# A change to a kernel

A Trainium2 kernel in raw Bass. Each change is traced through the code before it is run; then its result is given, and at the end why.

## The inputs

From the reference program:

~~~python
D_MODEL = 1024
BATCH = 1
SEQ = 512
DEPTH = 1
DEC_BATCH = 8
DEC_SEQ = 1
PAST_LEN = 2048
PAGE_SIZE = 128
MLA_HEADS = 8
D_NOPE = 128
D_ROPE = 64
D_QK = D_NOPE + D_ROPE
D_V = 128
D_LATENT = 512
ROPE_THETA = 10000.0
Q_BLOCK = 128
D_INNER = 2 * D_MODEL
SSM_HEADDIM = 64
SSM_HEADS = D_INNER // SSM_HEADDIM
SSM_GROUPS = 4
D_STATE = 128
CONV_W = 4
CONV_DIM = D_INNER + 2 * SSM_GROUPS * D_STATE
SSD_CHUNK = 128
PEER_HEADS = 8
N_KEYS = 128
N_EXPERTS = N_KEYS * N_KEYS
D_KEY = 256
PEER_TOPK = 16
TOK_BLOCK = 128
N_ADA = 6
EPS = 1e-6
IN_SPLITS = (MLA_HEADS * D_QK, D_LATENT, D_ROPE, D_INNER, CONV_DIM, SSM_HEADS, D_MODEL, D_MODEL)
IN_DIM = sum(IN_SPLITS)
IN_OFFSETS = tuple(int(v) for v in np.cumsum(IN_SPLITS)[:-1])
kernel_name = "hybrid_mla_ssd_peer_adaln_step"
~~~

The reference program's inputs, by name, type and shape:

~~~text
x_prompt: float32 [1, 512, 1024]
x_sample: float32 [8, 1, 1024]
c_prompt: float32 [1, 1024]
c_sample: float32 [8, 1024]
cache_ckv: float32 [1, 160, 128, 512]
cache_kpe: float32 [1, 160, 128, 64]
page_table: int32 [8, 16]
state_conv: float32 [1, 8, 3, 3072]
state_ssm: float32 [1, 8, 32, 64, 128]
w_ada: float32 [1, 1024, 6144]
b_ada: float32 [1, 6144]
g_mix: float32 [1, 1024]
w_in: float32 [1, 1024, 9312]
g_q: float32 [1, 192]
g_ckv: float32 [1, 512]
w_uk: float32 [1, 512, 8, 128]
w_uv: float32 [1, 512, 8, 128]
g_k: float32 [1, 192]
conv_w: float32 [1, 4, 3072]
conv_b: float32 [1, 3072]
dt_bias: float32 [1, 32]
a_log: float32 [1, 32]
d_skip: float32 [1, 32]
g_ssm: float32 [1, 2048]
w_br_a: float32 [1, 1024, 1024]
w_br_b: float32 [1, 2048, 1024]
w_out: float32 [1, 1024, 1024]
g_ffn: float32 [1, 1024]
peer_wq: float32 [1, 1024, 2048]
peer_keys1: float32 [1, 8, 128, 128]
peer_keys2: float32 [1, 8, 128, 128]
peer_u: float32 [1, 16384, 1024]
peer_v: float32 [1, 16384, 1024]
~~~

## The kernel

This version passes the check below. Parts that the changes do not touch are left out, as marked.

~~~python
from contextlib import ExitStack, contextmanager
import numpy as np
import concourse.bass as bass
from concourse import mybir
F32 = mybir.dt.float32
I32 = mybir.dt.int32
F32R = mybir.dt.float32r
U32 = mybir.dt.uint32
ALU = mybir.AluOpType
ACT = mybir.ActivationFunctionType
X = mybir.AxisListType.X
P = 128
D = 1024
KD = D // P
TP = 512
TS = 8
T = TP + TS
TT = TP // P
H = 8
NOPE, ROPE, DV, LAT = 128, 64, 128, 512
DQK = NOPE + ROPE
KL = LAT // P
PAST, PAGE = 2048, 128
NT = PAST // PAGE
DI, HD, SH, G, N = 2048, 64, 32, 4, 128
KI = DI // P
CD = DI + 2 * G * N
KC = CD // P
CW = 4
PH, NK, DK, TK = 8, 128, 256, 16
SL = PH * TK
IN = H * DQK + LAT + ROPE + DI + CD + SH + 2 * D
EPS = 1e-6
HALF = T // 2
NEG = -1e30
C_Q, C_CKV, C_KPE, C_Z, C_XBC, C_DT, C_GA, C_GB = 0, 12, 16, 17, 33, 57, 58, 66
class Chain:
    def __init__(self, eng, sem):
        self.eng, self.sem, self.n = eng, sem, 0
# ... lines 40 to 43 left out
class Mem:
    def __init__(self, nc, ctx, tag):
        self.nc, self.ctx, self.tag = nc, ctx, tag
    def sb(self, name, shape, dt=F32):
        return self.ctx.enter_context(self.nc.sbuf_tensor(f"{self.tag}_{name}", shape, dt))
    def ps(self, name, shape, dt=F32):
        return self.ctx.enter_context(self.nc.psum_tensor(f"{self.tag}_{name}", shape, dt))
    def sem(self, name):
        return self.nc.alloc_semaphore(f"{self.tag}_{name}")
@contextmanager
def own_semaphores(nc):
    before = nc.snapshot_sems()
# ... lines 56 to 60 left out
def constants(nc, K):
    with ExitStack() as ctx:
        m = Mem(nc, ctx, "cst")
        filled, made = m.sem("filled"), m.sem("made")
        block = ctx.enter_context(nc.Block())
        @block.gpsimd
        def _(pool):
            for tile, value in ((K["ident"], 0.0), (K["ones"], 1.0), (K["bias"], 0.0), (K["keep"], 1.0),
                                (K["swap"], 0.0), (K["last"], 0.0), (K["eps"], EPS)):
                pool.memset(tile[:], value).then_inc(filled, 1)
            pool.wait_ge(filled, 7)
            pool.affine_select(out=K["ident"][:, :], in_=K["ident"][:, :], compare_op=ALU.not_equal, fill=1.0,
                               base=0, pattern=[[-1, P]], channel_multiplier=1).then_inc(made, 1)
            pool.affine_select(out=K["bias"][:, :], in_=K["bias"][:, :], compare_op=ALU.is_ge, fill=NEG,
                               base=0, pattern=[[-1, P]], channel_multiplier=1).then_inc(made, 1)
            pool.affine_select(out=K["keep"][:, :], in_=K["keep"][:, :], compare_op=ALU.is_ge, fill=0.0,
                               base=0, pattern=[[1, P]], channel_multiplier=-1).then_inc(made, 1)
            pool.affine_select(out=K["swap"][:, :], in_=K["swap"][:, :], compare_op=ALU.not_equal, fill=-1.0,
                               base=-ROPE // 2, pattern=[[-1, ROPE]], channel_multiplier=1).then_inc(made, 1)
            pool.affine_select(out=K["last"][:, :], in_=K["last"][:, :], compare_op=ALU.not_equal, fill=1.0,
                               base=-TS, pattern=[[0, P]], channel_multiplier=1).then_inc(made, 1)
            pool.wait_ge(made, 5)
            pool.affine_select(out=K["swap"][:, :], in_=K["swap"][:, :], compare_op=ALU.not_equal, fill=1.0,
                               base=ROPE // 2, pattern=[[-1, ROPE]], channel_multiplier=1).then_inc(made, 1)
            pool.wait_ge(made, 6)
def head_channels(nc, K):
    with ExitStack() as ctx:
        m = Mem(nc, ctx, "hch")
        made = m.sem("made")
        block = ctx.enter_context(nc.Block())
        @block.gpsimd
        def _(pool):
            pool.memset(K["spread"][:, :], 1.0).then_inc(made, 1)
            pool.wait_ge(made, 1)
            pool.affine_select(out=K["spread"][:, :], in_=K["spread"][:, :], compare_op=ALU.is_ge, fill=0.0,
                               base=0, pattern=[[1, DI]], channel_multiplier=-HD).then_inc(made, 1)
# ... lines 97 to 126 stand in the diff
            for k in range(KD):
# ... lines 128 to 150 stand in the diff
    NA = len(tiles)
    halves = isinstance(outT, tuple)
    with ExitStack() as ctx:
        m = Mem(nc, ctx, tag)
        gain_bc = m.sb("gain", [P, D])
        mul_p, add_p, mul_s = m.sb("mul_p", [P, D]), m.sb("add_p", [P, D]), m.sb("mul_s", [TS, D])
        squares = m.sb("squares", [P, D])
        ss, ms, rms, rstd = (m.sb(n, [P, NA]) for n in ("ss", "ms", "rms", "rstd"))
        psB = m.ps("psB", [P, 4, 512])
        psT = m.ps("psT", [P, 2, 4, P])
        x_in, gain_in, spread = m.sem("x_in"), m.sem("gain_in"), m.sem("spread")
        summed, meaned, rooted = m.sem("summed"), m.sem("meaned"), m.sem("rooted")
        rounded = m.sem("rounded")
        normed, turned, copied, chain = m.sem("normed"), m.sem("turned"), m.sem("copied"), m.sem("chain")
        stats = [(P, slice(0, NP))] * prompt + [(TS, slice(NP, NA))] * samples
        block = ctx.enter_context(nc.Block())
        @block.sync
        def _(sp):
            sp.dma_start(gain_bc[:, :], gain.to_broadcast([P, D])).then_inc(gain_in, 16)
            for dst, src in load:
                sp.dma_start(dst, src).then_inc(x_in, 16)
        @block.scalar
        def _(act):
            act.wait_ge(x_in, 16 * len(load)) if load else None
            for t, n in enumerate(tiles):
                if t:
                    act.wait_ge(summed, t)
                act.activation(squares[0:n, :], x[0:n, t, :], ACT.Square, accum_out=ss[0:n, t:t + 1]).then_inc(summed, 1)
# ... lines 179 to 181 left out
            for j in range(2 * NA if halves else 0):
                t, c = j // 2, j % 2
                act.wait_ge(turned, j + 1)
                act.activation(outT[0][:, 4 * c:4 * c + 4, t * P:t * P + tiles[t]], psT[:, j % 2, :, 0:tiles[t]], ACT.Copy).then_inc(rounded, 1)
        @block.tensor
        def _(pe):
# ... lines 188 to 191 left out
            last.then_inc(spread, 1)
# ... lines 193 to 203 left out
        def _(dve):
# ... lines 205 to 210 left out
            dve.scalar_tensor_tensor(mul_s[:, :], K["ada"][0:TS, scale_at:scale_at + D], 1.0, gain_bc[0:TS, :],
                                     ALU.add, ALU.mult)
# ... lines 213 to 218 left out
            def copy(j):
                t, c = j // 2, j % 2
                n = tiles[t]
                place = (slice(None), slice(4 * c, 4 * c + 4), slice(t * P, t * P + n))
                if halves:
                    lower(dve, outT[0][place], outT[1][place], psT[:, j % 2, :, 0:n], rounded, copied, j + 1)
                else:
                    dve.wait_ge(turned, j + 1)
                    dve.tensor_copy(outT[place], psT[:, j % 2, :, 0:n]).then_inc(copied, 1)
# ... lines 228 to 246 left out
    for c, at in list(enumerate(columns))[first:end]:
# ... lines 248 to 265 left out
class Steps:
    def __init__(self, eng, sem, n, turn):
        self.eng, self.sem, self.size, self.base, self.n = eng, sem, n, turn * n, 0
    def __call__(self, ins):
        self.n += 1
        ins.then_inc(self.sem, 1)
        self.eng.wait_ge(self.sem, self.base + self.n)
    def full(self):
        assert self.n == self.size, self.n
def latents(nc, A, K, M, proj, outs):
    with ExitStack() as ctx:
        m = Mem(nc, ctx, "lat")
        raw, sq = m.sb("raw", [P, KL, T]), m.sb("sq", [P, KL, T])
        rstd, turned = m.sb("rstd", [P, 2, HALF]), m.sb("turned", [ROPE, 2, HALF])
# ... lines 280 to 282 left out
        psT, psK = m.ps("psT", [P, 2, 512]), m.ps("psK", [P, 2, 512])
        raw_in, squared, summed, swapped = m.sem("raw_in"), m.sem("squared"), m.sem("summed"), m.sem("swapped")
        rooted, ready, chain = m.sem("rooted"), m.sem("ready"), m.sem("chain")
        moved, copied = m.sem("moved"), m.sem("copied")
        stored = [m.sem(f"stored{b}") for b in range(2)]
        block = ctx.enter_context(nc.Block())
        flat = proj.rearrange("c p t -> (c p) t")
        halves = lambda ap: ap.rearrange("p (s t) -> p s t", s=2)
# ... lines 291 to 307 left out
        def _(act):
            act.wait_ge(raw_in, 80)
            act.activation(sq[:, :, :], raw[:, :, :], ACT.Square).then_inc(squared, 1)
            act.wait_ge(summed, 1)
            act.activation(rstd[:, :, :], psN[:, :, 0:HALF], ACT.Sqrt, scale=1.0 / LAT, bias=K["eps"][:, :]).then_inc(rooted, 1)
            act.wait_ge(ready, 1)
            act.activation(M["kpe_sq"][:, :], M["kpeT"][:, :], ACT.Square).then_inc(rooted, 1)
# ... lines 315 to 358 left out
def prompt_attention(nc, A, K, M, proj, oT):
    with ExitStack() as ctx:
# ... lines 361 to 363 left out
        turned, sq_n, sq_r = m.sb("turned", [ROPE, T]), m.sb("sq_n", [P, T]), m.sb("sq_r", [ROPE, T])
# ... lines 365 to 368 left out
        top, shift, total, share = (m.sb(n, [P, TT]) for n in ("top", "shift", "total", "share"))
        bank = [m.ps(f"bank{b}", [P, 512]) for b in range(8)]
        psV, psT, psO = bank[4], bank[5:7], bank[7]
        gq_n, gq_r, gk_n, gk_r = m.sb("gq_n", [P, 1]), m.sb("gq_r", [ROPE, 1]), m.sb("gk_n", [P, 1]), m.sb("gk_r", [ROPE, 1])
        gains_in, chain = m.sem("gains_in"), m.sem("chain")
# ... lines 374 to 379 left out
        block = ctx.enter_context(nc.Block())
        q_view = proj.rearrange("c p t -> (c p) t")
        @block.sync
        def _(sp):
            for tile, src in ((gq_n, A["g_q"][0, 0:NOPE]), (gq_r, A["g_q"][0, NOPE:DQK]),
                              (gk_n, A["g_k"][0, 0:NOPE]), (gk_r, A["g_k"][0, NOPE:DQK])):
                sp.dma_start(tile[:, :], src.rearrange("(p a) -> p a", a=1)).then_inc(gains_in, 16)
            for h in range(H):
                b = h % 2
                if h >= 2:
                    sp.wait_ge(head_done[b], h // 2)
                sp.dma_start(q_n[:, b, :], q_view[h * DQK:h * DQK + NOPE, :]).then_inc(head_in[b], 16)
                sp.dma_start(q_r[:, b, :], q_view[h * DQK + NOPE:(h + 1) * DQK, :]).then_inc(head_in[b], 16)
                sp.dma_start(w_uk[:, b], A["w_uk"].rearrange("l (k p) h d -> p (l k) (h d)", p=P)[:, :, h * NOPE:(h + 1) * NOPE]).then_inc(head_in[b], 16)
                sp.dma_start(w_uv[:, b], A["w_uv"].rearrange("l (k p) h d -> p (l k) (h d)", p=P)[:, :, h * DV:(h + 1) * DV]).then_inc(head_in[b], 16)
# ... lines 395 to 536 left out
                    then(dve.tensor_tensor(bank[q][:, w - P:w], bank[q][:, w - P:w], K["bias"][:, :], ALU.add))
# ... lines 538 to 558 left out
LAST = CW - 1 + TS
def convolution(nc, A, K, S, h_hi, h_lo, proj, outs):
    with ExitStack() as ctx:
# ... lines 562 to 568 left out
        rows_out = m.sb("rows_out", [LAST, 2, 512])
        ps, psP, psR = m.ps("ps", [P, 2, 2, 512]), m.ps("psP", [P, 2, 512]), m.ps("psR", [LAST, 2, 512])
        w_in = [m.sem(f"w_in{b}") for b in range(2)]
        rounded, lowered, multiplied, drained = (m.sem(n) for n in ("rounded", "lowered", "multiplied", "drained"))
        held_in, padded, turned, placed = m.sem("held_in"), m.sem("padded"), m.sem("turned"), m.sem("placed")
        began, summed, done, chain = m.sem("began"), m.sem("summed"), m.sem("done"), m.sem("chain")
        rows_stored = [m.sem(f"rows_stored{b}") for b in range(2)]
        rows_turned, rows_copied, stored = m.sem("rows_turned"), m.sem("rows_copied"), m.sem("stored")
        block = ctx.enter_context(nc.Block())
        PC = KC // 2
        w_view = A["w_in"].rearrange("l (k p) n -> p (l k) n", p=P)
        AT_KPE, AT_XBC, AT_DT = H * DQK + LAT, IN - 2 * D - SH - CD, IN - 2 * D - SH
        columns = chunks_from(AT_XBC, KC) + [AT_DT, AT_KPE]
        @block.sync
        def _(sp):
            weights_in(sp, w, w_view, w_in, lowered, columns, 0, 2)
            sp.dma_start(held[0:NR, :], A["state_conv"].rearrange("l b w c -> (l b w) c")).then_inc(held_in, 16)
            sp.dma_start(held[NR:NR + CW, :], A["conv_w"].rearrange("l w c -> (l w) c")).then_inc(held_in, 16)
            sp.dma_start(held[NR + CW:NP, :], A["conv_b"]).then_inc(held_in, 16)
            weights_in(sp, w, w_view, w_in, lowered, columns, 2, KC + 2)
            sp.dma_start(outs["conv_s"][0, :, 0:CW - 2, :], A["state_conv"][0, :, 1:CW - 1, :]).then_inc(stored, 16)
            sp.wait_ge(drained, KC + 2)
            sp.dma_start(proj[C_KPE], y[:, 0, :]).then_inc(stored, 16)
            sp.wait_ge(stored, 32)
        @block.gpsimd
        def _(pool):
            pool.memset(raw[:, :, 0:CW - 1], 0.0).then_inc(padded, 1)
            for c in range(KC + 2):
                round_weights(pool, w, w_hi, w_in, multiplied, rounded, c)
# ... lines 598 to 681 left out
def prompt_scan(nc, A, K, S, h_hi, h_lo, proj, acs_dram, outs):
    HP = SH // G
    GATES = 2 * D // P
    EACH = GATES // TT
    with ExitStack() as ctx:
# ... lines 687 to 689 left out
        ps = m.ps("ps", [P, 2, 2, 512])
        w_in = [m.sem(f"w_in{b}") for b in range(2)]
        out_stored = [m.sem(f"out_stored{b}") for b in range(2)]
        rounded, lowered, multiplied, drained = (m.sem(n) for n in ("rounded", "lowered", "multiplied", "drained"))
        w_view = A["w_in"].rearrange("l (k p) n -> p (l k) n", p=P)
# ... lines 695 to 700 left out
        bank = [m.ps(f"bank{b}", [P, 512]) for b in range(4)]
        read_in, turned, copied, cb_made = m.sem("read_in"), m.sem("turned"), m.sem("copied"), m.sem("cb_made")
        cb_masked, seg_made, decayed, exped, weighted = (m.sem(n) for n in ("cb_masked", "seg_made", "decayed", "exped", "weighted"))
        ce_made, x_weighted, summed, y_done, grown, state_done = (m.sem(n) for n in ("ce_made", "x_weighted", "summed", "y_done", "grown", "state_done"))
        end_exped, end_in, chain = m.sem("end_exped"), m.sem("end_in"), m.sem("chain")
        out_turned, out_copied = m.sem("out_turned"), m.sem("out_copied")
        stored = [m.sem(f"stored{b}") for b in range(2)]
        block = ctx.enter_context(nc.Block())
        acs_all = acs_dram.rearrange("(a h) t -> a h t", a=1)
        heads_of = lambda ap, g: ap[:, g * HP:(g + 1) * HP, :]
        TOKENS, CB, Y, GROWTH, USES = 0, 5, 6, 10, 14
# ... lines 712 to 726 left out
        def _(sp):
            columns = chunks_from(IN - 2 * D, GATES)
            weights_in(sp, w, w_view, w_in, lowered, columns, 0, 2)
            sp.dma_start(ce[:, :, :], acs_all[:, :, 0:P].to_broadcast([P, SH, P])).then_inc(read_in, 16)
            weights_in(sp, w, w_view, w_in, lowered, columns, 2, GATES)
            for q in range(4):
                sp.wait_ge(out_copied, q + 1)
                sp.dma_start(outs["ssm_p"][0, 0].rearrange("(k a) p n -> (a p) k n", a=2)[:, 4 * q:4 * q + 4, :],
                             state_out[:, q % 2, :].rearrange("p (k n) -> p k n", k=4)).then_inc(stored[q % 2], 16)
            sp.wait_ge(stored[0], 32)
            sp.wait_ge(stored[1], 32)
        @block.gpsimd
        def _(pool):
            for n in range(GATES):
                round_weights(pool, w, w_hi, w_in, multiplied, rounded, n)
# ... lines 742 to 887 left out
def sample_scan(nc, A, K, S, h_hi, h_lo, proj, acs_dram, outs):
    ORDER = 9
    with ExitStack() as ctx:
# ... lines 891 to 893 left out
        ps = m.ps("ps", [P, 2, 2, 512])
        w_in = [m.sem(f"w_in{b}") for b in range(2)]
        out_stored = [m.sem(f"out_stored{b}") for b in range(2)]
        rounded, lowered, multiplied, drained = (m.sem(n) for n in ("rounded", "lowered", "multiplied", "drained"))
        w_view = A["w_in"].rearrange("l (k p) n -> p (l k) n", p=P)
        CHUNKS = list(range(C_Q, C_KPE)) + list(range(C_Z, C_XBC))
        columns = chunks_from(0, C_KPE) + chunks_from(H * DQK + LAT + ROPE, KI)
        bias, a_log = m.sb("bias", [SH, 1]), m.sb("a_log", [SH, 1])
        psT = m.ps("psT", [P, 2, TT, SH])
        loaded, biased, magnitude, exped, a_made, ready = (m.sem(n) for n in ("loaded", "biased", "magnitude", "exped", "a_made", "ready"))
        turned, acs_stored, chain = m.sem("turned"), m.sem("acs_stored"), m.sem("chain")
        NB = 2
        st, tmp = m.sb("st", [P, NB, KI, N]), m.sb("tmp", [P, KI, N])
        NR_ = 2 * TS + 1
        rates_in, rates, dtx = m.sb("rates_in", [SH, NR_]), m.sb("rates", [P, KI, NR_]), m.sb("dtx", [P, KI, TS])
        y = m.sb("y", [P, KI, TS])
        psS, psB = m.ps("psS", [P, KI, NR_]), m.ps("psB", [P, 2, 512])
# ... lines 911 to 916 left out
        set_, spread, widened, bc_made, decayed, updated, summed, dtx_made = (m.sem(n) for n in (
            "set", "spread", "widened", "bc_made", "decayed", "updated", "summed", "dtx_made"))
        block = ctx.enter_context(nc.Block())
# ... lines 920 to 924 left out
        def _(sp):
            weights_in(sp, w, w_view, w_in, lowered, columns, 0, 2)
            sp.dma_start(bias[:, :], A["dt_bias"].rearrange("l h -> h l")).then_inc(loaded, 16)
            sp.dma_start(a_log[:, :], A["a_log"].rearrange("l h -> h l")).then_inc(loaded, 16)
            sp.dma_start(rates_in[:, 2 * TS:], A["d_skip"].rearrange("l h -> h l")).then_inc(loaded, 16)
            weights_in(sp, w, w_view, w_in, lowered, columns, 2, len(CHUNKS))
# ... lines 931 to 998 left out
        def _(dve):
# ... lines 1000 to 1039 left out
            for b in range(TS):
                at = {seq: c for c, seq in sequence_at.items()}[b]
# ... lines 1042 to 1064 left out
def gated_norm(nc, A, K, S, proj):
    with ExitStack() as ctx:
# ... lines 1067 to 1070 left out
        ps = m.ps("ps", [P, 2, 512])
        z_in = [m.sem(f"z_in{b}") for b in range(NB)]
        gated, silued, squared, added, rooted, chain = (m.sem(n) for n in ("gated", "silued", "squared", "added", "rooted", "chain"))
        gain_in = m.sem("gain_in")
        block = ctx.enter_context(nc.Block())
        @block.sync
        def _(sp):
            sp.dma_start(S["g_ssm"][:, :], A["g_ssm"].rearrange("l (k p) -> p (l k)", p=P), allow_slow_non_contiguous=True).then_inc(gain_in, 16)
            for k in range(KI):
                if k >= NB:
                    sp.wait_ge(gated, k - NB + 1)
                sp.dma_start(z[:, k % NB, :], proj[C_Z + k]).then_inc(z_in[k % NB], 16)
        @block.scalar
        def _(act):
            for k in range(KI + 1):
# ... lines 1086 to 1088 left out
                if k:
                    act.wait_ge(gated, k)
                    if k > NB:
                        act.wait_ge(added, k - NB)
                    act.activation(sq[:, (k - 1) % NB, :], S["x"][:, k - 1, :], ACT.Square).then_inc(squared, 1)
            act.wait_ge(added, KI)
            act.activation(rstd[:, :, :], ps[:, :, 0:HALF], ACT.Sqrt, scale=1.0 / DI, bias=K["eps"][:, :]).then_inc(rooted, 1)
        @block.tensor
        def _(pe):
            for k in range(KI):
                pe.wait_ge(squared, k + 1)
                for s in range(2):
                    last = pe.matmul(ps[:, s, 0:HALF], K["ones"][:, :], sq[:, k % NB, s * HALF:(s + 1) * HALF],
                                     start=(k == 0), stop=(k == KI - 1))
                last.then_inc(added, 1)
        @block.vector
        def _(dve):
            then = Chain(dve, chain)
            for k in range(KI):
                dve.wait_ge(silued, k + 1)
                dve.tensor_tensor(S["x"][:, k, :], S["x"][:, k, :], z[:, k % NB, :], ALU.mult).then_inc(gated, 1)
            dve.wait_ge(rooted, 1)
            then(dve.reciprocal(rstd[:, :, :], rstd[:, :, :]))
            dve.wait_ge(gain_in, 16)
            for k in range(KI):
                v = S["x"][:, k, :].rearrange("p (s t) -> p s t", s=2)
# ... lines 1115 to 1194 stand in the diff
                    pe.wait_ge(used, t - 1)
                for c in range(2):
                    for k in range(KD):
                        last = pe.matmul(ps[:, t % 2, c, :], mT[:, k, t * P:(t + 1) * P], w[:, k, c * 512:(c + 1) * 512], start=(k == 0), stop=(k == KD - 1))
                last.then_inc(summed, 1)
# ... lines 1200 to 1207 stand in the diff
                flat = ps[:, t % 2].rearrange("p c n -> p (c n)")
                then(dve.tensor_tensor(flat, flat, gate[:, :], ALU.mult))
                dve.tensor_tensor(x1[:, t, :], x1[:, t, :], flat, ALU.add).then_inc(used, 1)
GS = 4
UR, VR, NPG = 4, 8, 24
LAG, BEHIND = 6, 2
PAGE_LAG = 5
FIRST_PAGE, PAGE_SPAN = 40, 384
PE_EVERY = 8
UNITS, PARTS = TT * PH, 16
NSLOT, EXTRA = TT * SL, TK // 2
PAGES = TS * NT
QW = H
WX = QW + H * NOPE + QW
def after(eng, sem, n):
    if n > 0:
        eng.wait_ge(sem, n)
def search_buffers(m):
    return {"s2": m.sb("s2", [P, 2, NK]), "v": m.sb("v16", [P, 2, TK]), "at": m.sb("at", [P, 2, TK], U32),
# ... lines 1227 to 1231 left out
def search_part(dve, find, found, shifted, exped, chosen, i, p, s, ids, gate):
    s2, v, at, at_f, cand, cand2, best, j, part, part_f, hot, picked, exps, total, count = (find[k] for k in (
# ... lines 1234 to 1248 left out
    elif p == 3:
        dve.max_index(at[:, 0, 8:16], v[:, 0, 8:16], s2[:, 0, :])
        dve.max_index(at[:, 1, 8:16], v[:, 1, 8:16], s2[:, 1, :]).then_inc(found, 1)
# ... lines 1252 to 1283 left out
def experts(nc, A, K, L, parts, D_, outs):
    with ExitStack() as ctx:
        m = Mem(nc, ctx, "mix")
        h2, acc, gate2 = m.sb("h2", [P, 2, D]), m.sb("acc", [P, D]), m.sb("gate2", [P, D])
        ids, gate = m.sb("ids", [P, TT, SL], I32), m.sb("gate", [P, TT, SL])
# ... lines 1289 to 1321 left out
        w_a, w_out = e.sb("w_a", [P, H, D]), e.sb("w_out", [P, KD, D])
# ... lines 1323 to 1340 left out
        bank = [pair[b // 2][:, b % 2, :] for b in range(8)]
        psT, psK, psN, psO, psV = bank[0], bank[1], (bank[2], bank[3], bank[4]), bank[5], pair[3]
        S = m.sem
        x1_in, gain_in, add_in, const_in, table_in, wx_in = [S(f"x1_in{t}") for t in range(TT)], S("gain_in"), S("add_in"), S("const_in"), S("table_in"), S("wx_in")
        squared2, meaned2, rooted2, chain = S("squared2"), S("meaned2"), S("rooted2"), S("chain")
# ... lines 1346 to 1349 left out
        counted, zeroed, found, shifted, exped, chosen = (S(n) for n in ("counted", "zeroed", "found", "shifted", "exped", "chosen"))
# ... lines 1351 to 1367 left out
        block = ctx.enter_context(nc.Block())
# ... lines 1369 to 1799 left out
        def _(dve):
# ... lines 1801 to 1805 left out
            dve.tensor_reduce(sel[:, :], K["ident"][:, :].rearrange("p (g r) -> p r g", g=4)[:, 0:H, :], X, ALU.add)
            dve.tensor_reduce(mine[:, :], K["ident"][:, :].rearrange("p (j b) -> p b j", b=TS), X, ALU.add)
            dve.tensor_copy(mineT[:, :, :], K["ident"][0:TS, 0:TS].unsqueeze(1).to_broadcast([TS, P // TS, TS]))
# ... lines 1809 to 1830 left out
            def add(x):
                t, r = x // SL, x % VR
                c = coef[:, t % 2, x % SL:x % SL + 1]
                dve.wait_ge(v_in[r], 16 * (x // VR + 1))
                if x % SL == 0:
                    after(dve, y_made, t)
                    dve.tensor_scalar(acc[:, :], v[:, r, :], c, None, ALU.mult).then_inc(v_used[r], 1)
                else:
                    before = x - 1 - by_pe(x - 1)
                    dve.wait_ge(v_used[before % VR], before // VR + 1)
                    dve.scalar_tensor_tensor(acc[:, :], v[:, r, :], c, acc[:, :], ALU.mult, ALU.add).then_inc(v_used[r], 1)
# ... lines 1842 to 1851 left out
            for x in range(XEND):
# ... lines 1853 to 1867 left out
                    dve.tensor_scalar(diag8[:, :], K["ident"][0:H, 0:H], top_row[:, :], None, ALU.mult).then_inc(diag8_made, 1)
# ... lines 1869 to 1887 left out
                    dve.tensor_tensor(mT_s[:, :, :].rearrange("p k b -> p (k b)"), bank[3][:, 0:KD * TS], parts["gate_a"][:, :, :].rearrange("p k b -> p (k b)"), ALU.mult).then_inc(chain, 1)
# ... lines 1889 to 1937 left out
                if x >= GS + 1 and (x - GS - 1) % GS == 0:
                    g = (x - GS - 1) // GS
                    half, at = g * GS // SL % 2, g * GS % SL
# ... lines 1941 to 1963 left out
def sample_queries(nc, A, K, M, L, W):
    with ExitStack() as ctx:
# ... lines 1966 to 1973 left out
        psT, psQ = m.ps("psT", [P, 2, LAT]), m.ps("psQ", [P, KL, TS, H])
        psK, psR, psE = m.ps("psK", [TS, 2, 512]), m.ps("psR", [TS, TS * H]), m.ps("psE", [TS, ROPE])
        loaded, scaled, turned, copied, q_head, q_copied = (m.sem(k) for k in ("loaded", "scaled", "turned", "copied", "q_head", "q_copied"))
        keyed, squared, rooted, scored, chain, masked, zeroed = (m.sem(k) for k in ("keyed", "squared", "rooted", "scored", "chain", "masked", "zeroed"))
        meaned = m.sem("meaned")
        block = ctx.enter_context(nc.Block())
        @block.sync
        def _(sp):
            sp.dma_start(gk_n[:, :], A["g_k"][0, 0:NOPE].rearrange("(p a) -> p a", a=1)).then_inc(loaded, 16)
            sp.dma_start(gk_r[:, :], A["g_k"][0, NOPE:DQK].rearrange("(p a) -> p a", a=1)).then_inc(loaded, 16)
        @block.gpsimd
        def _(pool):
            pool.memset(mask[:, :, :], 0.0).then_inc(zeroed, 1)
            pool.wait_ge(zeroed, 1)
            pool.affine_select(out=mask[:, :, :], in_=mask[:, :, :], compare_op=ALU.is_equal, fill=NEG, base=0,
                               pattern=[[-1, TS], [0, H]], channel_multiplier=1).then_inc(masked, 1)
# ... lines 1990 to 2016 left out
        def _(act):
            for h in range(H):
                act.wait_ge(turned, h + 1)
                if h >= 2:
                    act.wait_ge(q_head, h - 1)
                act.activation(w_ukT[:, h % 2, :], psT[:, h % 2, :], ACT.Copy).then_inc(copied, 1)
            act.wait_ge(keyed, 1)
            act.activation(sq[:, :, :].rearrange("p h d -> p (h d)"), psK[:, :, :].rearrange("p c n -> p (c n)"), ACT.Square).then_inc(squared, 1)
            act.activation(kpe_sq[:, :], psE[:, :], ACT.Square, accum_out=kss[:, :]).then_inc(squared, 1)
            act.wait_ge(meaned, 1)
            act.activation(rstd[:, :], ss[:, :], ACT.Sqrt, scale=1.0 / DQK, bias=K["eps"][0:TS, :]).then_inc(rooted, 1)
# ... lines 2028 to 2046 left out
def fetch(nc, tag, W, tiles):
    with ExitStack() as ctx:
        sems = {name: Mem(nc, ctx, tag).sem(name) for name in dict.fromkeys(n for n, _, _ in tiles)}
        block = ctx.enter_context(nc.Block())
        @block.sync
        def _(sp):
            for name, tile, src in tiles:
                sp.dma_start(tile, src).then_inc(sems[name], 16)
    W.update({name + "_in": sem for name, sem in sems.items()})
def step(nc, A, outs, D_):
    with ExitStack() as whole:
        m = Mem(nc, whole, "all")
        K = {name: m.sb(name, shape) for name, shape in (
            ("ident", [P, P]), ("ones", [P, P]), ("eps", [P, 1]))}
        L = {"q_lat": m.sb("q_lat", [P, KL, TS, H]), "q_rope": m.sb("q_rope", [ROPE, TS, H]), "new": m.sb("new", [TS, TS, H]),
             "ckv_new": m.sb("ckv_new", [TS, LAT]), "o_lat": m.sb("o_lat", [P, TS, KL * H])}
        parts = {"gate_a": m.sb("gate_a", [P, KD, TS]), "b": m.sb("part_b", [P, KD, TS])}
        by_tile = lambda ap: ap.rearrange("t p d -> p t d")
        with ExitStack() as front:
# ... lines 2066 to 2072 stand in the diff
                 "dt_tok": m.sb("dt_tok", [P, TT, SH]), "acs_tok": m.sb("acs_tok", [P, TT, SH])}
            with ExitStack() as part:
                part.enter_context(own_semaphores(nc))
                n = Mem(nc, part, "inp")
# ... lines 2077 to 2085 stand in the diff
                              x, A["g_mix"], 0, D, x, (h_hi, h_lo))
                with ExitStack() as steps:
                    o = Mem(nc, steps, "stx")
                    K["spread"] = o.sb("spread", [SH, DI])
                    S["dt_raw"] = o.sb("dt_raw", [SH, T])
                    head_channels(nc, K)
                    convolution(nc, A, K, S, h_hi, h_lo, D_["proj"], outs)
# ... lines 2093 to 2099 stand in the diff
                M = {"ckvT": n.sb("ckvT", [P, KL, T]), "kpeT": n.sb("kpeT", [ROPE, T]), "kpe_sq": n.sb("kpe_sq", [ROPE, T]),
                     "ckv_s": L["ckv_new"], "cos": n.sb("cos", [ROPE, T]), "sin": n.sb("sin", [ROPE, T]),
                     "qs_n": n.sb("qs_n", [P, H * TS]), "qs_r": n.sb("qs_r", [ROPE, H * TS])}
                latents(nc, A, K, M, D_["proj"], outs)
                L["w_uk"], W = n.sb("w_uk", [P, KL, H * NOPE]), {}
# ... lines 2105 to 2117 stand in the diff
            experts(nc, A, K, L, parts, D_, outs)
def copies(nc, tag, pairs, name):
    with ExitStack() as ctx:
        done = Mem(nc, ctx, tag).sem(name)
        block = ctx.enter_context(nc.Block())
        @block.sync
        def _(sp):
            for to, of in pairs:
                sp.dma_start(to, of).then_inc(done, 16)
            sp.wait_ge(done, 16 * len(pairs))
def store(nc, tag, pairs):
    copies(nc, tag, [(to, of[:]) for to, of in pairs], "stored")
def load(nc, tag, pairs):
    copies(nc, tag, [(to[:], of) for to, of in pairs], "loaded")
_INS = ['x_prompt', 'x_sample', 'c_prompt', 'c_sample', 'cache_ckv', 'cache_kpe', 'page_table', 'state_conv', 'state_ssm',
        'w_ada', 'b_ada', 'g_mix', 'w_in', 'g_q', 'g_ckv', 'w_uk', 'w_uv', 'g_k', 'conv_w', 'conv_b', 'dt_bias', 'a_log',
        'd_skip', 'g_ssm', 'w_br_a', 'w_br_b', 'w_out', 'g_ffn', 'peer_wq', 'peer_keys1', 'peer_keys2', 'peer_u', 'peer_v']
_OUTS = [('y_p', (1, TP, D)), ('y_s', (TS, 1, D)), ('ckv_p', (1, 1, TP, LAT)), ('kpe_p', (1, 1, TP, ROPE)),
# ... lines 2136 to 2143 left out
def kernel(**inputs):
# ... lines 2145 to 2149 left out
    arrays, A = {}, {}
    def give(name, a):
        arrays[f"in_{name}"] = a
        A[name] = nc.dram_tensor(f"in_{name}", a.shape, _mybir.dt.from_np(a.dtype), kind="ExternalInput").ap()
# ... lines 2154 to 2159 left out
    D_ = {name: nc.dram_tensor(f"keep_{name}", shape, dt, kind="Internal").ap() for name, shape, dt in (
# ... lines 2161 to 2165 left out
~~~

## The check

Each version is built for the chip and then run in the instruction-level simulator with its race detector on. The run must end, and the outputs must be finite and agree with the reference within bounds. A version can fail by a data race, a semaphore race, a deadlock, NaN or inf, wrong values, a read of memory that it has not written, or a refusal by the build. The simulator fills memory that was never written with NaN and refuses most reads of bytes that still belong to an earlier tile. The race detector takes semaphore waits and drains, with what follows from them, as order. Queue order serves between TensorE's matmuls and transposes, except in the row-tile case below; on another engine it does not order a compute instruction's write after an earlier compute instruction's read, whatever the distance. It also counts as data races, when nothing orders them, two engines on one PSUM bank and 32-partition quadrant, reads included; two matmuls from different row tiles of one tiling mode into one bank and quadrant; and two Pool instructions in which different Q7 cores both read or both write the same 16 partitions, the cores being counted from each operand's start partition. A wait on an engine's compute instruction covers its earlier compute instructions. Most reads of SBUF or PSUM bytes last written under another tensor's name are refused, padding included.

## Change 1, to the kernel above

~~~diff
--- before.py
+++ after.py
@@ -97,30 +97,64 @@
             pool.wait_ge(made, 2)
             pool.affine_select(out=K["spread"][:, :], in_=K["spread"][:, :], compare_op=ALU.is_ge, fill=0.0,
                                base=HD - 1, pattern=[[-1, DI]], channel_multiplier=HD)
+WIDE = 32
+ADA_GROUP = 512
+class AdaWeights:
+    def __init__(self, nc, m, A, K, columns, banks):
+        self.A, self.K, self.columns, self.banks = A, K, columns, banks
+        self.cT = K["cT"]
+        self.w = m.sb("w_ada", [P, 2, KD, ADA_GROUP])
+        self.quarters, self.bias = m.sb("quarters", [P, 2, ADA_GROUP]), m.sb("bias", [TS + 1, 2, ADA_GROUP])
+        self.w_in, self.bias_in = [m.sem(f"ada_in{b}") for b in range(2)], [m.sem(f"bias_in{b}") for b in range(2)]
+        self.multiplied, self.copied, self.summed, self.added = (m.sem("ada_" + n) for n in ("multiplied", "copied", "summed", "added"))
+    def load(self, sp, j):
+        at, b = self.columns[j], j % 2
+        if j >= 2:
+            sp.wait_ge(self.added, j - 1)
+        sp.dma_start(self.w[:, b], self.A["w_ada"].rearrange("l (k p) n -> p (l k) n", p=P)[:, :, at:at + ADA_GROUP]).then_inc(self.w_in[b], 16)
+        sp.dma_start(self.bias[:, b, :], self.A["b_ada"][:, at:at + ADA_GROUP].to_broadcast([TS + 1, ADA_GROUP])).then_inc(self.bias_in[b], 16)
+    def multiply(self, pe, j, ps):
+        b = j % 2
+        pe.wait_ge(self.w_in[b], 16 * (j // 2 + 1))
+        if j >= self.banks:
+            pe.wait_ge(self.copied, j + 1 - self.banks)
+        for k in range(KD):
+            q = k % 4
+            last = pe.matmul(ps[WIDE * q:WIDE * q + WIDE, :], self.cT[:, k, :], self.w[:, b, k, :], start=(k < 4), stop=(k >= 4), skip_group_check=True)
+        last.then_inc(self.multiplied, 1)
+    def copy(self, act, j, ps):
+        act.wait_ge(self.multiplied, j + 1)
+        if j >= 2:
+            act.wait_ge(self.summed, j - 1)
+        act.activation(self.quarters[:, j % 2, :], ps, ACT.Copy).then_inc(self.copied, 1)
+    def total(self, pe, j, ps):
+        pe.wait_ge(self.copied, j + 1)
+        if j >= self.banks:
+            pe.wait_ge(self.added, j + 1 - self.banks)
+        pe.matmul(ps[0:TS + 1, :], self.K["sum4"][:, :], self.quarters[:, j % 2, :], start=True, stop=True).then_inc(self.summed, 1)
+    def add(self, dve, j, ps, out):
+        dve.wait_ge(self.summed, j + 1)
+        dve.wait_ge(self.bias_in[j % 2], 16 * (j // 2 + 1))
+        dve.tensor_tensor(out, ps[0:TS + 1, :], self.bias[:, j % 2, :], ALU.add).then_inc(self.added, 1)
 def conditioning(nc, A, K):
-    NG = 6 * D // 512
     with ExitStack() as ctx:
         m = Mem(nc, ctx, "ada")
-        c_rows, cT = m.sb("c_rows", [TS + 1, D]), m.sb("cT", [P, KD, TS + 1])
-        bias = m.sb("bias", [TS + 1, 6 * D])
-        w = m.sb("w", [P, 2, KD, 512])
-        psT, psA = m.ps("psT", [P, KD, TS + 1]), m.ps("psA", [TS + 1, 2, 512])
-        c_in, bias_in = m.sem("c_in"), m.sem("bias_in")
-        w_in = [m.sem(f"w_in{b}") for b in range(2)]
-        turned, cT_ready = m.sem("turned"), m.sem("cT_ready")
-        summed = [m.sem(f"summed{b}") for b in range(2)]
-        added = [m.sem(f"added{b}") for b in range(2)]
+        c_rows = m.sb("c_rows", [TS + 1, D])
+        psT = m.ps("psT", [P, KD, TS + 1])
+        psA, psB = m.ps("psA", [P, 2, 512]), m.ps("psB", [P, 2, 512])
+        c_in, turned, cT_ready, zeroed, made = m.sem("c_in"), m.sem("turned"), m.sem("cT_ready"), m.sem("zeroed"), m.sem("made")
+        NG = 2 * D // ADA_GROUP
+        ada = AdaWeights(nc, m, A, K, [ADA_GROUP * j for j in range(NG)], 2)
         block = ctx.enter_context(nc.Block())
-        w_view = A["w_ada"].rearrange("l (k p) n -> p (l k) n", p=P)
         @block.sync
         def _(sp):
             sp.dma_start(c_rows[0:TS, :], A["c_sample"]).then_inc(c_in, 16)
             sp.dma_start(c_rows[TS:TS + 1, :], A["c_prompt"]).then_inc(c_in, 16)
-            sp.dma_start(bias[:, :], A["b_ada"].to_broadcast([TS + 1, 6 * D])).then_inc(bias_in, 16)
-            with sp.Fori(0, NG // 2) as i:
-                for b in range(2):
-                    sp.wait_ge(summed[b], i)
-                    sp.dma_start(w[:, b], w_view[:, :, bass.ds(i * 1024 + b * 512, 512)]).then_inc(w_in[b], 16)
+            for j in range(NG):
+                ada.load(sp, j)
+        @block.gpsimd
+        def _(pool):
+            pool.memset(K["cT"][:, :, :], 0.0).then_inc(zeroed, 1)
         @block.tensor
         def _(pe):
             pe.wait_ge(c_in, 32)
@@ -128,23 +162,22 @@
                 last = pe.transpose(psT[:, k, :], c_rows[:, k * P:(k + 1) * P], K["ident"][0:TS + 1, 0:TS + 1])
             last.then_inc(turned, 1)
             pe.wait_ge(cT_ready, 1)
-            with pe.Fori(0, NG // 2) as i:
-                for b in range(2):
-                    pe.wait_ge(w_in[b], i * 16 + 16)
-                    pe.wait_ge(added[b], i)
-                    for k in range(KD):
-                        last = pe.matmul(psA[:, b, :], cT[:, k, :], w[:, b, k, :], start=(k == 0), stop=(k == KD - 1))
-                    last.then_inc(summed[b], 1)
+            pe.wait_ge(made, 1)
+            for j in range(NG):
+                ada.multiply(pe, j, psA[:, j % 2, :])
+                ada.total(pe, j, psB[:, j % 2, :])
+        @block.scalar
+        def _(act):
+            for j in range(NG):
+                ada.copy(act, j, psA[:, j % 2, :])
         @block.vector
         def _(dve):
+            dve.wait_ge(zeroed, 1)
+            dve.tensor_reduce(K["sum4"][:, :], K["ident"][:, :].rearrange("p (g r) -> p r g", g=4)[:, 0:TS + 1, :], X, ALU.add).then_inc(made, 1)
             dve.wait_ge(turned, 1)
-            dve.tensor_copy(cT[:, :, :], psT[:, :, :]).then_inc(cT_ready, 1)
-            dve.wait_ge(bias_in, 16)
-            with dve.Fori(0, NG // 2) as i:
-                for b in range(2):
-                    dve.wait_ge(summed[b], i + 1)
-                    at = bass.ds(i * 1024 + b * 512, 512)
-                    dve.tensor_tensor(K["ada"][:, at], psA[:, b, :], bias[:, at], ALU.add).then_inc(added[b], 1)
+            dve.tensor_copy(K["cT"][:, :, 0:TS + 1], psT[:, :, :]).then_inc(cT_ready, 1)
+            for j in range(NG):
+                ada.add(dve, j, psB[:, j % 2, :], K["ada"][:, j * ADA_GROUP:(j + 1) * ADA_GROUP])
 def modulated(nc, K, tag, load, x, gain, shift_at, scale_at, out, outT, prompt=True, samples=True):
     NP = TT if prompt else 0
     tiles = [P] * NP + [TS] * samples
@@ -1115,80 +1148,106 @@
                 last = dve.scalar_tensor_tensor(v, v, S["g_ssm"][:, k:k + 1], rstd[:, :, :], ALU.mult, ALU.mult)
 WQ = 2 * P
 BIG = -3.0e38
-def merge(nc, A, K, proj, oT, yT, mT, parts, W, x1):
+def merge(nc, A, K, proj, oT, yT, mT, parts, W, x1, ada_dram):
     with ExitStack() as ctx:
         m = Mem(nc, ctx, "mrg")
         wa, wb = m.sb("wa", [P, 2, H, P]), m.sb("wb", [P, 2, KI, P])
-        gate, part = m.sb("gate", [P, 2, 2, T]), m.sb("part", [P, TP])
+        gate, part = m.sb("gate", [P, 2, 2, T]), m.sb("part", [P, 2, TP])
+        rows_out = m.sb("rows_out", [TS + 1, 2, ADA_GROUP])
         psA, psB = m.ps("psA", [P, 2, 512]), m.ps("psB", [P, 2, 2, 512])
-        w_in, gate_in, opened, summed, used = ([m.sem(f"{n}{b}") for b in range(2)]
-                                               for n in ("w_in", "gate_in", "opened", "summed", "used"))
-        chain = m.sem("chain")
+        psC, psD = m.ps("psC", [P, 512]), m.ps("psD", [P, 512])
+        w_in, gate_in = ([m.sem(f"{n}{b}") for b in range(2)] for n in ("w_in", "gate_in"))
+        opened, multiplied, gated, parted, used = (m.sem(n) for n in ("opened", "multiplied", "gated", "parted", "used"))
+        rows_stored = [m.sem(f"rows_stored{b}") for b in range(2)]
+        ada = AdaWeights(nc, m, A, K, [2 * D + ADA_GROUP * j for j in range(KD)], 1)
         block = ctx.enter_context(nc.Block())
-        def chunks(eng, body):
-            with eng.Fori(0, KD // 2) as i:
-                for b in range(2):
-                    body(i, b, i * 2 + b)
         @block.sync
         def _(sp):
-            def load(i, b, d):
-                at = bass.ds(d * P, P)
-                sp.wait_ge(summed[b], i)
+            for d in range(KD):
+                b, at = d % 2, slice(d * P, (d + 1) * P)
+                if d >= 2:
+                    sp.wait_ge(multiplied, d - 1)
                 sp.dma_start(wa[:, b], A["w_br_a"].rearrange("l (k p) n -> p (l k) n", p=P)[:, :, at]).then_inc(w_in[b], 16)
                 sp.dma_start(wb[:, b], A["w_br_b"].rearrange("l (k p) n -> p (l k) n", p=P)[:, :, at]).then_inc(w_in[b], 16)
-                sp.wait_ge(used[b], i)
+                if d >= 2:
+                    sp.wait_ge(used, d - 1)
                 for j, c in enumerate((C_GA, C_GB)):
-                    sp.dma_start(gate[:, b, j, :], proj.rearrange("c p t -> p c t")[:, bass.ds(d + c, 1), :]).then_inc(gate_in[b], 16)
-            chunks(sp, load)
+                    sp.dma_start(gate[:, b, j, :], proj[c + d]).then_inc(gate_in[b], 16)
+                ada.load(sp, d)
+                if d == 3:
+                    sp.dma_start(W["w_out"][:], A["w_out"].rearrange("l (k p) n -> p (l k) n", p=P)).then_inc(W["w_out_in"], 16)
+                    sp.dma_start(x1[:], A["x_prompt"].rearrange("b (t p) d -> p (b t) d", p=P)).then_inc(W["x_in"], 16)
         @block.tensor
         def _(pe):
-            def product(i, b, d):
-                pe.wait_ge(w_in[b], i * 32 + 32)
-                pe.wait_ge(used[b], i)
+            for d in range(KD):
+                b = d % 2
+                pe.wait_ge(w_in[b], 32 * (d // 2 + 1))
+                if d >= 2:
+                    pe.wait_ge(used, d - 1)
                 for k in range(H):
                     pe.matmul(psA[:, b, :], wa[:, b, k, :], oT[:, k, :], start=(k == 0), stop=(k == H - 1))
+                if d:
+                    ada.total(pe, d - 1, psD[:, :])
                 for k in range(KI):
                     for s in range(2):
                         last = pe.matmul(psB[:, b, s, 0:HALF], wb[:, b, k, :], yT[:, k, s * HALF:(s + 1) * HALF], start=(k == 0), stop=(k == KI - 1))
-                last.then_inc(summed[b], 1)
-            chunks(pe, product)
+                last.then_inc(multiplied, 1)
+                ada.multiply(pe, d, psC[:, :])
+            ada.total(pe, KD - 1, psD[:, :])
         @block.scalar
         def _(act):
-            def open_(i, b, d):
-                act.wait_ge(gate_in[b], i * 32 + 32)
-                act.activation(gate[:, b], gate[:, b], ACT.Sigmoid).then_inc(opened[b], 1)
-            chunks(act, open_)
-            act.dma_start(W["w_out"][:], A["w_out"].rearrange("l (k p) n -> p (l k) n", p=P)).then_inc(W["w_out_in"], 16)
-            act.dma_start(x1[:], A["x_prompt"].rearrange("b (t p) d -> p (b t) d", p=P)).then_inc(W["x_in"], 16)
+            def store_rows(j):
+                at = 2 * D + ADA_GROUP * j
+                act.wait_ge(ada.added, j + 1)
+                act.dma_start(ada_dram[:, at:at + ADA_GROUP], rows_out[:, j % 2, :]).then_inc(rows_stored[j % 2], 16)
+            for d in range(KD):
+                b = d % 2
+                act.wait_ge(gate_in[b], 32 * (d // 2 + 1))
+                act.activation(gate[:, b], gate[:, b], ACT.Sigmoid).then_inc(opened, 1)
+                if d:
+                    ada.copy(act, d - 1, psC[:, :])
+                if d >= 2:
+                    store_rows(d - 2)
+            ada.copy(act, KD - 1, psC[:, :])
+            store_rows(KD - 2)
+            store_rows(KD - 1)
+            for b in range(2):
+                act.wait_ge(rows_stored[b], 16 * (KD // 2))
         @block.vector
         def _(dve):
-            def sum_(i, b, d):
-                then = Steps(dve, chain, 4, d)
-                row = lambda tile: tile[:, bass.ds(d, 1), :].rearrange("p a t -> p (a t)")
+            def add_row(j):
+                if j >= 2:
+                    dve.wait_ge(rows_stored[j % 2], 16 * (j // 2))
+                ada.add(dve, j, psD[0:TS + 1, :], rows_out[:, j % 2, :])
+            for d in range(KD):
+                b = d % 2
                 gate_b = gate[:, b, 1, :]
-                dve.wait_ge(opened[b], i + 1)
-                dve.wait_ge(summed[b], i + 1)
-                then(dve.tensor_tensor(gate_b.rearrange("p (s t) -> p s t", s=2), psB[:, b, :, 0:HALF], gate_b.rearrange("p (s t) -> p s t", s=2), ALU.mult))
-                then(dve.tensor_tensor(part[:, :], psA[:, b, :], gate[:, b, 0, 0:TP], ALU.mult))
-                then(dve.tensor_tensor(row(mT), part[:, :], gate_b[:, 0:TP], ALU.add))
-                dve.tensor_scalar(row(parts["b"]), gate_b[:, TP:], 1.0, None, ALU.mult)
-                then(dve.tensor_scalar(row(parts["gate_a"]), gate[:, b, 0, TP:], 1.0, None, ALU.mult))
-                dve.sem_inc(used[b], 1)
-                then.full()
-            chunks(dve, sum_)
-def residual(nc, A, K, mT, W, x1):
+                halves = lambda ap: ap.rearrange("p (s t) -> p s t", s=2)
+                dve.wait_ge(opened, d + 1)
+                dve.wait_ge(multiplied, d + 1)
+                dve.tensor_tensor(halves(gate_b), psB[:, b, :, 0:HALF], halves(gate_b), ALU.mult).then_inc(gated, 1)
+                dve.tensor_tensor(part[:, b, :], psA[:, b, :], gate[:, b, 0, 0:TP], ALU.mult).then_inc(parted, 1)
+                dve.tensor_copy(parts["gate_a"][:, d, :], gate[:, b, 0, TP:])
+                dve.wait_ge(gated, d + 1)
+                dve.tensor_copy(parts["b"][:, d, :], gate_b[:, TP:])
+                dve.wait_ge(parted, d + 1)
+                dve.tensor_tensor(mT[:, d, :], part[:, b, :], gate_b[:, 0:TP], ALU.add).then_inc(used, 1)
+                if d:
+                    add_row(d - 1)
+            add_row(KD - 1)
+def residual(nc, A, K, mT, W, x1, ada_dram):
     w = W["w_out"]
     with ExitStack() as ctx:
         m = Mem(nc, ctx, "res")
         gate = m.sb("gate", [P, D])
-        ps, psG = m.ps("ps", [P, 2, 2, 512]), m.ps("psG", [P, 2, 512])
-        spread, summed, used, chain = (m.sem(k) for k in ("spread", "summed", "used", "chain"))
+        ps = m.ps("ps", [P, 2, 2, 512])
+        gate_in, summed, used, chain = (m.sem(k) for k in ("gate_in", "summed", "used", "chain"))
         block = ctx.enter_context(nc.Block())
+        @block.sync
+        def _(sp):
+            sp.dma_start(gate[:, :], ada_dram[TS:TS + 1, 2 * D:3 * D].to_broadcast([P, D])).then_inc(gate_in, 16)
         @block.tensor
         def _(pe):
-            for c in range(2):
-                last = pe.matmul(psG[:, c, :], K["last"][:, :], K["ada"][:, 2 * D + c * 512:2 * D + (c + 1) * 512], start=True, stop=True)
-            last.then_inc(spread, 1)
             pe.wait_ge(W["w_out_in"], 16)
             for t in range(TT):
                 if t >= 2:
@@ -1200,8 +1259,7 @@
         @block.vector
         def _(dve):
             then = Chain(dve, chain)
-            dve.wait_ge(spread, 1)
-            then(dve.tensor_copy(gate[:, :], psG[:, :, :].rearrange("p c n -> p (c n)")))
+            dve.wait_ge(gate_in, 16)
             dve.wait_ge(W["x_in"], 16)
             for t in range(TT):
                 dve.wait_ge(summed, t + 1)
@@ -2066,7 +2124,7 @@
             front.enter_context(own_semaphores(nc))
             m = Mem(nc, front, "frt")
             K.update({name: m.sb(name, shape) for name, shape in (
-                ("bias", [P, P]), ("keep", [P, P]), ("swap", [ROPE, ROPE]), ("last", [TS + 1, P]))})
+                ("bias", [P, P]), ("keep", [P, P]), ("swap", [ROPE, ROPE]), ("last", [TS + 1, P]), ("cT", [P, KD, WIDE]), ("sum4", [P, TS + 1]))})
             constants(nc, K)
             S = {"x": m.sb("x", [P, KC, T]), "skip": m.sb("skip", [P, KI]), "g_ssm": m.sb("g_ssm", [P, KI]),
                  "acs": m.sb("acs", [SH, T]), "dt": m.sb("dt", [SH, T]), "a": m.sb("a", [SH, 1]), "decay_s": m.sb("decay_s", [SH, TS]),
@@ -2077,9 +2135,8 @@
                 h_hi, h_lo = n.sb("h_hi", [P, KD, T], F32R), n.sb("h_lo", [P, KD, T], F32R)
                 with ExitStack() as rows_:
                     o = Mem(nc, rows_, "inx")
-                    K["ada"] = o.sb("ada", [TS + 1, 6 * D])
+                    K["ada"] = o.sb("ada", [TS + 1, 2 * D])
                     conditioning(nc, A, K)
-                    store(nc, "sad", [(D_["ada"], K["ada"])])
                     x = o.sb("x", [P, TT + 1, D])
                     modulated(nc, K, "mod1", [(x[:, 0:TT, :], A["x_prompt"].rearrange("b (t p) d -> p (b t) d", p=P)),
                                               (x[0:TS, TT, :], A["x_sample"].rearrange("b t d -> (b t) d"))],
@@ -2093,7 +2150,7 @@
                     sample_scan(nc, A, K, S, h_hi, h_lo, D_["proj"], D_["acs"], outs)
                 prompt_scan(nc, A, K, S, h_hi, h_lo, D_["proj"], D_["acs"], outs)
             gated_norm(nc, A, K, S, D_["proj"])
-            oT = m.sb("oT", [P, H * T])
+            oT = S["x"][:, KI:KC, :].rearrange("p k t -> p (k t)")
             with ExitStack() as part:
                 part.enter_context(own_semaphores(nc))
                 n = Mem(nc, part, "mla")
@@ -2105,13 +2162,11 @@
                 fetch(nc, "ft1", W, [("w_uk", L["w_uk"][:], A["w_uk"].rearrange("l (k p) h d -> p (l k) (h d)", p=P))])
                 prompt_attention(nc, A, K, M, D_["proj"], oT)
                 sample_queries(nc, A, K, M, L, W)
-            K["ada"] = m.sb("ada", [TS + 1, 6 * D])
-            load(nc, "lad", [(K["ada"], D_["ada"])])
             mT, x1 = m.sb("mT", [P, KD, TP]), m.sb("x1", [P, TT, D])
             W = {"w_out": m.sb("w_out", [P, KD, D])}
             W.update({name: m.sem(name) for name in ("w_out_in", "x_in")})
-            merge(nc, A, K, D_["proj"], oT[:, :].rearrange("p (h t) -> p h t", h=H)[:, :, 0:TP], S["x"][:, 0:KI, :], mT, parts, W, x1)
-            residual(nc, A, K, mT, W, x1)
+            merge(nc, A, K, D_["proj"], S["x"][:, KI:KC, 0:TP], S["x"][:, 0:KI, :], mT, parts, W, x1, D_["ada"])
+            residual(nc, A, K, mT, W, x1, D_["ada"])
             store(nc, "sx1", [(by_tile(D_["x1"]), x1)])
         with ExitStack() as part:
             part.enter_context(own_semaphores(nc))
~~~

### Trace

1. Hunks in order.
 - `AdaWeights`/`conditioning`: unrolled adaLN product, now only columns 0:2D (NG = 4). Each product is split over four 32-row quadrants of one bank, copied by ScalarE to `quarters`, and summed through `K["sum4"]`. PSUM: `psT` 1 bank, `psA` 2, `psB` 2. New sems `ada_in`, `bias_in`, `multiplied`, `copied`, `summed`, `added`, `zeroed`, `made`.
 - `merge`: loops unrolled; adaLN columns 2D:6D computed beside it, `psC`/`psD` added, rows stored to `ada_dram`; `part` doubled; `w_out`/`x1` loads moved to sync.
 - `residual`: gate read from `ada_dram` instead of through `K["last"]`.
 - `step`: `cT`, `sum4` added, `K["ada"]` 2D wide, the "sad"/"lad" copies removed, `oT` is now a view of `S["x"]` chunks 16:24.

2. Conditioning set-up. Pool fills `cT` [128, 8, 32] with 0 and raises `zeroed`; VectorE waits `zeroed` before `tensor_copy(K["cT"][:, :, 0:TS + 1], ...)`, so the two writes are ordered. PE waits `cT_ready` and `made`, so it sees both writes and `sum4`. The reduction gives sum4[p, r] = 1 when p mod 32 = r, r < 9. Columns 9:32 of `cT` are zeros, so all 128 rows of the bank are written and finite.

3. Does interleaving four groups in one bank break accumulation? `start=(k < 4)`: k = 0..3 open rows 0, 32, 64, 96; k = 4..7 accumulate into the same quadrants. The Trainium skill's PSUM page says that on trn2 a clear reaches only the written quadrants, and groups in different quadrants are independent. All operands use K = 128 at partition 0, so only column tiles differ, not row tiles. `stop=(k >= 4)` marks each last one. Four partial products then sum to the same dot product.

4. `AdaWeights` hand-offs, banks = 2, j = 2: the load waits `added` ≥ 1; add 0 waited `summed`, total 0 waited `copied`, copy 0 waited `multiplied`, so slot 0 of `w` and `bias` is free. Multiply 2 waits `copied` ≥ 1, total 2 waits `added` ≥ 1, copy 2 waits `summed` ≥ 1. At j = 3 the numbers are 2 throughout. `w_in[b]` waits 16 then 32, with the second load issued only after the first was consumed, so no foreign increment can satisfy a wait.

5. With banks = 1 in `merge`: multiply j ≥ 1 waits `copied` ≥ j, total j waits `added` ≥ j. `psC` is never written while ScalarE reads, nor `psD` while VectorE reads. Banks: psA 2 + psB 4 + psC 1 + psD 1 = 8, exactly the available PSUM.

6. Can the engines wait in a ring? Trip d = 0: PE multiplies and raises both counts; act sigmoids; dve finishes `used` = 1. Trip d = 1: PE's `total(0)` needs copy 0, which act does after sigmoid 1, needing gate 1, which sync loads with no wait. Middle trip d = 4: total 3 needs `copied` 4 (act trip 4, after gate 4, after `used` ≥ 3 from dve trip 2) and `added` 3 (add 2, end of dve trip 3, needing total 2 in PE trip 3). Sync trip 4's `ada.load` waits `added` ≥ 3, also dve trip 3. Act's `store_rows(2)` waits the same. Last: total 7 needs copy 7 after act's loop; dve's add 7 needs `rows_stored[1]` ≥ 48, stores 1, 3, 5, the last issued in act trip 7. Every dependency points backward; the program drains.

7. `part[:, b]` is rewritten on VectorE at d over the read by the `mT` add of d−2, and VectorE never waits on `used`. Is this write-after-read open? VectorE waits `multiplied` ≥ d+1, and PE waited `used` ≥ d−1 before that product. At d = 2: PE waits `used` ≥ 1, so the read of trip 0 is finished. That chain orders it. The same one covers psA/psB reuse.

8. Gate buffer: the DMA at d ≥ 2 waits `used` ≥ d−1, raised by the last VectorE instruction of trip d−2, which covers the two unsignalled copies ahead of it. In-place `gate_b` has `gated` ≥ d+1 before both its readers; `part` has `parted`. `gate_a` reads plane 0, which trip d no longer writes after the sigmoid (`opened`).

9. `rows_out`: add j ≥ 2 waits `rows_stored[j % 2]` ≥ 16·(j//2); at j = 2, 16; at j = 7, 48. One store per slot is in flight. Act ends waiting 64 on both, so the DRAM rows have landed before `residual` reads row 8, columns 2D:3D. Eight groups from 2D cover 2D:6D. Columns 0:2D of `ada_dram` are no longer written; the lines of `experts` that read it are left out, so nothing can be concluded there.

10. `K["ada"]` narrowed: `modulated(..., 0, D, ...)` reads 0:2D only, which four groups fill. No printed later line uses `K["ada"]`.

11. `oT` view: KC − KI = 8 chunks of 520, contiguous, same 8·T size. `gated_norm` touches chunks below 16, and the scans that need B and C are done before. Same tensor name for writer and reader, and `merge` reads 0:TP, as before. The `prompt_attention` writing lines are left out; shape and indexing match.

12. SBUF during `merge`, bytes per partition. Whole: ident 512, ones 512, eps 4, q_lat 1024, q_rope 256, new 256, ckv_new 2048, o_lat 1024, parts 512 = 6148. Front: 512+512+256+512+1024+36 = 2852; x 49920; skip and g_ssm 128; acs and dt 4160; a and decay_s 36; dt_tok and acs_tok 1024; mT 16384, x1 16384, w_out 32768. Running total 129804. Merge: wa 8192, wb 16384, gate 8320, part 4096, rows_out 4096, w_ada 32768, quarters 4096, bias 4096 = 82048. Sum 211852 against about 212,800: about 1,000 spare; 32-byte rounding takes 84. It fits, narrowly.

13. Operands: ScalarE reads PSUM to SBUF; VectorE adds take one PSUM input; DMAs touch only SBUF/DRAM; Pool only SBUF. Moved loads still raise `w_out_in` and `x_in` by 16, which `residual` waits for.

14. Weighing: no fault found. The riskiest new access is the `part[:, b]` rewrite, closed by PE's `pe.wait_ge(used, d - 1)` ahead of `multiplied`; next is the narrow SBUF fit and the unseen reader of `ada_dram`. The forecast is that the version should pass.

Verdict before the run: it passes the check (chance of passing: 79 in 100).

### Result

The version passed the check. It also gave the right result on a Trainium2 chip.

## Why change 1 passed

A near version failed with a data race:

~~~text
PsumBankConflict: PSUM bank conflict (core 0): PE WRITE(mrg_psD) and the earlier DVE READ(mrg_psD) both use PSUM bank 7, partitions 0-31, and nothing orders them: the earlier instruction is DVE instruction #1068 and engine PE is only synchronized with DVE instructions through #1062.
Prior Instruction I-9423 : DVE TensorTensor wait:S[mrg_bias_in0]>=16 out=[dt.float32@mrg_rows_out_set:[[1024, 9], [1, 512]]] in=[dt.float32@mrg_psD_set:[[512, 9], [1, 512]], dt.float32@mrg_bias_set:[[1024, 9], [1, 512]]] op=AluOpType.add  update:S[mrg_ada_added]++1
[cut]
~~~

From that version to this one (the hunks that bear on the fault; one other is left out):

~~~diff
--- before.py
+++ after.py
@@ -101,6 +101,6 @@
 ADA_GROUP = 512
 class AdaWeights:
-    def __init__(self, nc, m, A, K, columns):
-        self.A, self.K, self.columns = A, K, columns
+    def __init__(self, nc, m, A, K, columns, banks):
+        self.A, self.K, self.columns, self.banks = A, K, columns, banks
         self.cT = K["cT"]
         self.w = m.sb("w_ada", [P, 2, KD, ADA_GROUP])
@@ -117,6 +117,6 @@
         b = j % 2
         pe.wait_ge(self.w_in[b], 16 * (j // 2 + 1))
-        if j >= 2:
-            pe.wait_ge(self.added, j - 1)
+        if j >= self.banks:
+            pe.wait_ge(self.copied, j + 1 - self.banks)
         for k in range(KD):
             q = k % 4
@@ -130,4 +130,6 @@
     def total(self, pe, j, ps):
         pe.wait_ge(self.copied, j + 1)
+        if j >= self.banks:
+            pe.wait_ge(self.added, j + 1 - self.banks)
         pe.matmul(ps[0:TS + 1, :], self.K["sum4"][:, :], self.quarters[:, j % 2, :], start=True, stop=True).then_inc(self.summed, 1)
     def add(self, dve, j, ps, out):
@@ -1156,6 +1158,7 @@
         psC, psD = m.ps("psC", [P, 512]), m.ps("psD", [P, 512])
         w_in, gate_in = ([m.sem(f"{n}{b}") for b in range(2)] for n in ("w_in", "gate_in"))
-        opened, multiplied, gated, parted, used, rows_stored = (m.sem(n) for n in ("opened", "multiplied", "gated", "parted", "used", "rows_stored"))
-        ada = AdaWeights(nc, m, A, K, [2 * D + ADA_GROUP * j for j in range(KD)])
+        opened, multiplied, gated, parted, used = (m.sem(n) for n in ("opened", "multiplied", "gated", "parted", "used"))
+        rows_stored = [m.sem(f"rows_stored{b}") for b in range(2)]
+        ada = AdaWeights(nc, m, A, K, [2 * D + ADA_GROUP * j for j in range(KD)], 1)
         block = ctx.enter_context(nc.Block())
         @block.sync
@@ -1197,5 +1200,5 @@
                 at = 2 * D + ADA_GROUP * j
                 act.wait_ge(ada.added, j + 1)
-                act.dma_start(ada_dram[:, at:at + ADA_GROUP], rows_out[:, j % 2, :]).then_inc(rows_stored, 16)
+                act.dma_start(ada_dram[:, at:at + ADA_GROUP], rows_out[:, j % 2, :]).then_inc(rows_stored[j % 2], 16)
             for d in range(KD):
                 b = d % 2
@@ -1209,10 +1212,11 @@
             store_rows(KD - 2)
             store_rows(KD - 1)
-            act.wait_ge(rows_stored, 16 * KD)
+            for b in range(2):
+                act.wait_ge(rows_stored[b], 16 * (KD // 2))
         @block.vector
         def _(dve):
             def add_row(j):
                 if j >= 2:
-                    dve.wait_ge(rows_stored, 16 * (j - 1))
+                    dve.wait_ge(rows_stored[j % 2], 16 * (j // 2))
                 ada.add(dve, j, psD[0:TS + 1, :], rows_out[:, j % 2, :])
             for d in range(KD):
~~~

The tightest place is `psD`: one bank in `merge`, written by PE in `total` and read by VectorE in `add`. `total` waits `copied` for its operand, and, with `banks` = 1, `pe.wait_ge(self.added, j + 1 - self.banks)`, so total j starts only after add j−1 has read the bank.

The near version lacked that wait. Its `multiply` waited `added` ≥ j−1, and only from j = 2: right for two alternating banks, one add short for a single one. The message's DVE instruction waits `bias_in0` ≥ 16, which is add 0, so the PE write is likely total 1, in PE's trip d = 2. By then PE had waited `used` ≥ 1, the `mT` add of trip 0. Five VectorE instructions of trip 1 and then add 0 follow it, which fits "through #1062" and #1068.

The deciding rule is in the message and on the skill's PSUM page alike: two engines on one bank and quadrant need an order. `psC` is kept by `copied` ≥ j.

The near diff also splits `rows_stored` per slot. The DMA page says that two DMAs in flight on one semaphore can meet a wait early; the near version ran with the shared form, but the printed message is about `psD`, so that form's effect here is not shown.

The trace in hindsight. The forecast was right. Step 5 decided it: total j waits `added` ≥ j, so `psD` is never written under its reader, which is the near version's fault; step 9 closed the per-slot store counts.

One phrase is false, in step 8: "raised by the last VectorE instruction of trip d−2". `used` is raised by the `mT` add, and from trip 1 on `add_row` follows it; the copies are still ahead of it, so the conclusion stands.

The byte sum (211852, about 1,000 spare) and the counts at d = 4 and j = 7 recount correctly. The pass settles the SBUF fit and the unseen reader of `ada_dram` for this check. Step 11 left the `prompt_attention` writes open, as their lines are left out.

To carry over. When a helper written for two alternating PSUM banks is reused with one, recompute for each bank how many earlier reads the writing engine has waited for.
